# A change to a kernel

A Trainium2 kernel in raw Bass. Each change is traced through the code before it is run; then its result is given, and at the end why.

## The inputs

From the reference program:

~~~python
D_MODEL = 1024
BATCH = 1
SEQ = 256
DEPTH = 1
D_FF = 2816
PLE_DIM = 256
HG_HEADS = 4
HG_KDIM = 128
HG_VDIM = 128
HG_FDIM = HG_HEADS * HG_KDIM
HG_WIDTH = HG_HEADS * HG_VDIM
CHUNK = 64
MLA_HEADS = 4
Q_LORA = 256
KV_LORA = 128
NOPE_DIM = 128
ROPE_DIM = 64
V_DIM = 128
QK_DIM = NOPE_DIM + ROPE_DIM
MLA_WIDTH = MLA_HEADS * V_DIM
QBLOCK = 128
ROPE_THETA = 10000.0
MIX_WIDTH = HG_WIDTH + MLA_WIDTH
IN_SIZES = (HG_FDIM, HG_FDIM, HG_WIDTH, HG_WIDTH, Q_LORA, KV_LORA, ROPE_DIM)
IN_WIDTH = sum(IN_SIZES)
EPS = 1e-6
POOL_GROUPS = 4
POOL_WINDOWS = (2, 4, 8, 16)
POOL_GROUP_W = 128
POOL_W = POOL_GROUPS * POOL_GROUP_W
POOL_OUT_GROUP_W = D_MODEL // POOL_GROUPS
ATTN_HEADS = 16
HEAD_DIM = 64
ATTN_W = ATTN_HEADS * HEAD_DIM
Q_BLOCK = 128
N_BRANCH = 2
IN_W = POOL_W + 3 * ATTN_W + ATTN_HEADS + N_BRANCH * D_MODEL
PEER_HEADS = 8
N_KEYS = 128
N_EXPERTS = N_KEYS * N_KEYS
PEER_HALF = 128
PEER_KEY_DIM = 2 * PEER_HALF
PEER_TOPK = 16
TOK_CHUNK = 128
N_MOD = 6
def setup_inputs(seed=0):
    out = dict(first_inputs(seed))
    for name, value in second_inputs(seed + 1).items():
        if name != "x":
            out[name + "_2"] = value
    return out
def setup_inputs(seed=0):
    import zlib
    import numpy as np
    out = dict(_drawn_inputs(seed))
    spreads = {}
    factors = {'ln_ffn1': 4.16,
     'ln_mix': 2.889,
     'hg_out_norm': 4.942,
     'q_a_norm': 8.0,
     'kv_a_norm': 7.815,
     'ln_ffn2': 5.098,
     'ln_ple': 64.0,
     'norm1_g_2': 4.739,
     'pool_scale_2': 6.008,
     'norm2_g_2': 31.832,
     'final_g_2': 7.905}
    for name, (base, spread) in spreads.items():
        noise = np.random.default_rng([zlib.crc32(name.encode()), seed]).standard_normal(out[name].shape)
        drawn = base * np.exp(spread * noise) if base else spread * noise
        out[name] = __import__('jax').numpy.asarray(drawn.astype(out[name].dtype))
    for name, factor in factors.items():
        out[name] = (out[name] * factor).astype(out[name].dtype)
    return out
~~~

## The kernel

This version passes the check below. Parts that the changes do not touch are left out, as marked.

~~~python
from contextlib import ExitStack
import numpy as np
import concourse.bass as bass
from concourse import mybir
P = 128
T = 256
TB = T // P
D = 1024
C = D // P
FF = 2816
FC = FF // P
FB = FF // T
HH = 4
ROPE = 64
QK = 128 + ROPE
AH = 16
AD = 64
PH = 8
NK = 128
TK = 16
EPS = 1e-6
SLOT = C * T
TILE = SLOT // 2
RAW = 2
TILES = 4
BANKS = 4
# ... lines 27 to 30 left out
SLOTS = 16
GROUP = 4
GROUPS = TK // GROUP
FEW = 4
# ... lines 35 to 41 stand in the diff
I32 = mybir.dt.int32
U32 = mybir.dt.uint32
ALU = mybir.AluOpType
# ... lines 45 to 48 left out
S_IN = S_DOWN1 + C
N_IN = 10
S_OUT = S_IN + N_IN
S_FFN2 = S_OUT + 4
S_DOWN2 = S_FFN2 + 2 * FB
S_PLE = S_DOWN2 + C
S_IN2 = S_PLE + 4
N_IN2 = 22
S_OUT2 = S_IN2 + N_IN2
S_PQ = S_OUT2 + 4
S_END = S_PQ + PH
DOWN_SLOTS = C * FC // (2 * C)
def weight_slot(n):
    return n + (DOWN_SLOTS - C) * ((n >= S_IN) + (n >= S_PLE))
W_END = weight_slot(S_END)
def tiles_after(n):
    for first in (S_DOWN1, S_DOWN2):
        if first <= n < first + C:
            return 2 * weight_slot(first) + -(-FC * (n - first + 1) // C)
    return 2 * weight_slot(n) + 2
def on_vector(tile):
# ... lines 70 to 78 stand in the diff
    mine = on_vector(tile)
    return "low_dve" if mine else "low_pool", sum(on_vector(t) == mine for t in range(tile + 1))
# ... lines 81 to 86 stand in the diff
        out[name] = (at, at + width)
        at += width
    return out, at
VEC, N_VEC = columns([("ffn1", C), ("mix", C), ("ffn2", C), ("ple", C), ("final1", C), ("norm1", C),
                      ("norm2", C), ("pool_scale", C), ("hg_norm", HH), ("q_a", 2), ("kv_a", 1),
                      ("lb", 2 * HH), ("c", C), ("b_mod", 6 * C), ("b_f", 1)])
CON, N_CON = columns([("ident", P), ("swap", ROPE), ("causal", 2 * P), ("iota", TK), ("inv_freq", 1),
# ... lines 94 to 112 left out
def program(nc, a, out):
    with ExitStack() as ctx:
        sems = {}
        def S(name):
            if name not in sems:
                sems[name] = ctx.enter_context(nc.semaphore(name))
            return sems[name]
        def sb(name, shape, dt=F32):
            return ctx.enter_context(nc.sbuf_tensor(name, shape, dt))
        ps = ctx.enter_context(nc.psum_tensor("ps", [P, 8, 512], F32))
        ring = sb("ring", [P, RAW, SLOT])
# ... lines 124 to 126 left out
        keys = sb("keys", [P, 2 * PH, P])
        with nc.sbuf_tensor("rows_l", [P, 2 * D], F32) as rows_l:
# ... lines 129 to 132 left out
        sq = sb("sq", [P, C, T])
        ones = sb("ones", [P, P])
        zeros = sb("zeros", [P, P])
        pT = sb("pT", [P, 2, T])
        eps = sb("eps", [P, 2])
        mod = sb("mod", [P, 6 * C])
        coef = sb("coef", [P, 4 * C])
        silu = sb("silu", [P, 2, T])
        lb = sb("lb", [P, 8, HH])
        sin = sb("sin", [ROPE, T])
        with nc.sbuf_tensor("rows_s", [P, 2 * D], F32) as rows_s:
# ... lines 144 to 147 left out
        rstd = sb("rstd", [P, 2, T])
        rinv = sb("rinv", [P, 2 * TB])
        with nc.sbuf_tensor("rows_w", [P, 4, 2 * D], F32) as rows_w:
# ... lines 151 to 156 stand in the diff
            pass
        gh = sb("gh", [P, FC, T], F32R)
# ... lines 159 to 166 left out
        def heads(ap, n):
            return ap.rearrange("p (h t) -> p h t", h=n)
        def V(name, j=0, n=1):
            lo = VEC[name][0] + j
            return vec[:, lo:lo + n]
        def K(name, rows=P):
            lo, hi = CON[name]
            return con[0:rows, lo:hi]
        ident = K("ident")
# ... lines 176 to 215 left out
        qT = heads(e["qT"], 4)
        h2 = e["h2"].rearrange("p (b n) -> p b n", b=TB)
        gtrow, fgrow = small[:, PH * 512:PH * 512 + D], e["qT"]
        gtb = inv_count[:, :, :].rearrange("p g t -> p (g t)").rearrange("p (c t) -> p c t", c=C)
        rows_a = heads(e["rows"], 6)
        out_rows = h[:, :, :].rearrange("p c t -> p (c t)").rearrange("p (b n) -> p b n", b=TB)
        scores = small[:, 0:PH * 512].rearrange("p (h b n) -> p h b n", h=PH, b=TB)
        squares = scores[:, 0:4, 0, :]
        def pair(r):
            return ps[:, r, :].rearrange("p (t n) -> p t n", t=2)
        def prob_columns(pr, i):
            hd = i % 4
# ... lines 228 to 248 stand in the diff
        def unit(j):
            few = e["few"][:, j % FEW * 96:(j % FEW + 1) * 96]
            return {"expo": few[:, 0:16], "total": few[:, 16:17], "less": few[:, 17:18], "inv": few[:, 18:19],
                    "dots": few[:, 32:48], "act": few[:, 48:64], "w": few[:, 64:80], "index": few[:, 80:96].bitcast(U32),
# ... lines 253 to 260 left out
        def _(sp):
            def row(src, at):
                return src[at, :, :] if isinstance(at, int) else src[bass.ds(at, 1), :, :].rearrange("a p n -> p (a n)")
            def load(slot, turn=0):
                r, src = slot % RAW, row(a["w"], turn + slot)
                if slot >= RAW:
                    for t in range(2):
                        name, n = low_part(2 * (slot - RAW) + t)
                        sp.wait_ge(S(name), turn + n)
                        if not isinstance(turn, int):
                            sp.sem_inc(S("sp_waited"), 1)
                sp.dma_start(ring[:, r, :], src).then_inc(S(f"landed{r}"), 16)
            def load_mod(j, turn=0):
                r, src = j % MOD_RING, row(a["wmod"], turn + j)
                if j >= MOD_RING or not isinstance(turn, int):
                    sp.wait_ge(S("mod_summed"), turn + (j - MOD_RING + 1))
                sp.dma_start(wm[:, r, :, :].rearrange("p k n -> p (k n)"), src
                             ).then_inc(S(f"mod_landed{r}"), 16)
            def load_later(i):
# ... lines 280 to 288 left out
                if i == 5:
                    sp.dma_start(wf[:, :, :], a["wf"]).then_inc(S("small_landed"), 16)
                    sp.dma_start(pT[:, :, :], a["p"]).then_inc(S("p_landed"), 16)
                if i == 6:
                    sp.dma_start(keys[:, :, :], a["keys"]).then_inc(S("small_landed"), 16)
# ... lines 294 to 312 left out
            for half in range(2):
                at = slice(half * C // 2, (half + 1) * C // 2)
                sp.dma_start(h[:, at, :], a["x"][:, at, :]).then_inc(S(f"x_landed{half}"), 16)
            load(0)
            load(1)
            swiglu(0, 0)
            for slot in range(weight_slot(S_IN) + RAW, weight_slot(S_FFN2) + RAW):
# ... lines 320 to 327 stand in the diff
            sp.dma_start(out[P:T, 0:512], out_rows[:, 1, 0:512]).then_inc(S("stored"), 16)
            sp.wait_ge(S("stored"), 16 * 3)
        @block.tensor
        def _(pe):
            mm = nc.tensor.matmul
            def bank(n, turn=0):
                if n >= BANKS:
                    pe.wait_ge(S("banks_freed"), turn + (n - BANKS + 1))
                return n % BANKS
# ... lines 337 to 340 left out
            def features(n, turn=0, split_at=None, between=None, halves=(0, 1)):
                r = bank(n, turn)
                for t in halves:
                    tile = 2 * weight_slot(n) + t
                    hi, lo = split_tile(tile, turn)
                    to = pair(r)[:, t, :]
                    for k in range(C):
                        if split_at is not None and t == 0:
                            pe.wait_ge(S("high_x"), split_at * C + k + 1)
                        mm(to, hi[:, k, :], nh[:, k, :], start=(k == 0), stop=False)
                        mm(to, lo[:, k, :], nh[:, k, :], start=False, stop=False)
                    for k in range(C):
                        if split_at is not None and t == 0:
                            pe.wait_ge(S("low_x"), split_at * C + k + 1)
                        last = mm(to, hi[:, k, :], nl[:, k, :], start=False, stop=(k == C - 1))
                    last.then_inc(S("tiles_done"), 1)
                    if between and t == 0:
                        between()
            def tokens(n):
# ... lines 360 to 364 left out
                hi, lo = (w[:, at:at + 2, :].rearrange("p t (k n) -> p t k n", k=C) for w in (whi, wlo))
                for b in range(TB):
                    for k in range(C):
                        cols = slice(b * P, (b + 1) * P)
# ... lines 369 to 372 left out
                last.then_inc(S("tiles_done"), 2)
# ... lines 374 to 380 left out
            def keep_busy(n, bank):
                for _ in range(n):
                    mm(ps[:, bank, 3 * P:4 * P], ones[:, :], ones[:, :], start=True, stop=True, skip_group_check=True)
# ... lines 384 to 404 left out
            def swiglu(n, mod, blocks_before, m, split_at):
# ... lines 406 to 417 left out
                for j in range(C):
                    r = bank(first + j)
                    to = ps[:, r, 0:T]
                    for k in range(FC):
# ... lines 422 to 425 left out
                        if at % C == 0:
                            hi, lo = split_tile(tile)
# ... lines 428 to 431 left out
                        if w == C - 1:
                            last.then_inc(S("tiles_done"), 1)
# ... lines 434 to 449 left out
            def plain_spread():
                pe.wait_ge(S("plain_inverted"), 1)
                for b in range(TB):
# ... lines 453 to 459 stand in the diff
                        extra(j)
                    if j >= 1:
                        for c in (2 * j - 2, 2 * j - 1):
                            square_sum(m, c)
                            if plain:
# ... lines 465 to 471 stand in the diff
                    plain_sum(C - 1)
                else:
                    keep_busy(3, bank=(slot + 2) % BANKS)
# ... lines 475 to 482 left out
            def turn_probs(n, at):
                probs, inverse = at["pr"], at["dg"]
                pe.wait_ge(S("inverses"), 2 * n + 1)
                for hd in range(4):
                    cols = slice(hd * P, (hd + 1) * P)
# ... lines 488 to 495 left out
            def values(n, value):
# ... lines 497 to 501 left out
                last.then_inc(S("attended"), 1)
# ... lines 503 to 605 left out
            for hd in range(HH):
                to = ps[:, hd // 2, (hd % 2) * T:(hd % 2 + 1) * T]
                cols = slice(hd * P, (hd + 1) * P)
# ... lines 609 to 617 left out
            def mla_score(hd, b, to):
                at, upto = slice(b * P, (b + 1) * P), (b + 1) * P
                mm(to, qn[:, hd, at], kn[:, hd, 0:upto], start=True, stop=False)
                return mm(to, rot[0:ROPE, hd, at], rot[0:ROPE, HH, 0:upto], start=False, stop=True)
            def mla_value(hd):
                to = ps[:, 5 + hd // 2, (hd % 2) * T:(hd % 2 + 1) * T]
                pt = m["prT"]
                cols = slice(hd * P, (hd + 1) * P)
# ... lines 626 to 664 left out
            def fa_score(group):
                def score(hd, b, to):
                    head = 4 * group + hd
                    return mm(to, qp[:, head, b * P:(b + 1) * P], kp[:, head, 0:(b + 1) * P], start=True, stop=True)
                return score
            def fa_value(group):
                def value(hd):
                    head = 4 * group + hd
                    rows = slice((hd % 2) * AD, (hd % 2 + 1) * AD)
                    to = ps[rows, 4, (hd // 2) * T:(hd // 2 + 1) * T]
                    pt, cols = s["prT"], slice(head * AD, (head + 1) * AD)
# ... lines 676 to 702 left out
            pe.wait_ge(S("banks_freed"), S_IN2 + 8)
# ... lines 704 to 729 left out
            features(slot + 9, halves=(0,))
            pool_product(2)
            features(slot + 9, halves=(1,))
# ... lines 733 to 742 stand in the diff
                                  keys[:, 2 * hd + p, :], start=True, stop=True)
                last.then_inc(S("key_scores"), 1)
# ... lines 745 to 777 stand in the diff
                    for c in range(C):
# ... lines 779 to 802 stand in the diff
            own = Chain(act, S("act_own"), S("act_waited"))
            act.dma_start(vec[:, :], a["vec"]).then_inc(S("vec_landed"), 16)
# ... lines 805 to 807 left out
            def square(m, c):
                if m == 0:
                    act.wait_ge(S(f"x_landed{c // (C // 2)}"), 16)
                else:
                    n = {1: S_DOWN1, 2: S_OUT, 3: S_DOWN2, 4: S_PLE, 5: S_OUT2}[m] + (c if m in (1, 3) else c // 2)
                    product(n)
                    act.wait_ge(S("banks_freed"), n + 1)
# ... lines 815 to 817 left out
                fn(sq[:, c, :], h[:, c, :], ACT.Square, scale=scale).then_inc(S("squared"), 1)
            def plain_square(c):
                fn(ga[:, c, :], h[:, c, :], ACT.Square).then_inc(S("plain_squared"), 1)
            def load_root():
                fn(std[:, 1, 4:5], eps[:, 0:1], ACT.Sqrt)
            def root(m):
                act.wait_ge(S("sum_ready"), m + 1)
# ... lines 825 to 836 stand in the diff
                slot = tile // 2
                if tile % 2 == 0:
                    act.wait_ge(S(f"landed{slot % RAW}"), turn * (16 // RAW) + 16 * (slot // RAW + 1))
                if tile >= TILES:
                    act.wait_ge(S("tiles_done"), turn * 2 + (tile - TILES + 1))
                at = (tile % 2) * TILE
                fn(whi[:, tile % TILES, :], ring[:, slot % RAW, at:at + TILE], ACT.Copy).then_inc(S("high_w"), 1)
# ... lines 844 to 850 stand in the diff
                highs(tiles_after(n) + TILES, turn)
                act.wait_ge(S("tiles_done"), turn * 2 + tiles_after(n))
            def high_x(c, x=sq):
                fn(nh[:, c, :], x[:, c, :], ACT.Copy).then_inc(S("high_x"), 1)
# ... lines 855 to 867 left out
            def bounds_exp():
                act.wait_ge(S("lb_shifted"), 1)
                fn(lb[:, 2:4, :], lb[:, 0:2, :], ACT.Exp).then_inc(S("lb_exp"), 1)
# ... lines 871 to 874 left out
            def gate(n, b, before, turn=0):
# ... lines 876 to 878 left out
                fn(silu[:, :, :], pair(n % BANKS), ACT.Silu).then_inc(S("silu_ready"), 1)
                product(n + 1, turn)
                act.wait_ge(S("banks_freed"), turn + n + 2)
                fn(gh[:, 2 * b:2 * b + 2, :] if isinstance(b, int) else gh[:, bass.ds(b * 2, 2), :],
                   silu[:, :, :], ACT.Copy).then_inc(S("high_gu"), 1)
# ... lines 884 to 956 left out
            fn(ostd[:, :, :].rearrange("p h t -> p (h t)"), ps[:, 2:4, :].rearrange("p b n -> p (b n)"), ACT.Sqrt,
               bias=eps[:, 0:1], scale=1.0 / P).then_inc(S("hg_std"), 1)
# ... lines 959 to 1065 left out
            turned = 0
            def gate_exp(j):
                u = unit(j)
                act.wait_ge(S("chosen"), j + 1)
                fn(u["expo"], u["vals"][:, 32:48], ACT.Exp, bias=u["less"], accum_out=u["total"]
                   ).then_inc(S("gates_exp"), 1)
# ... lines 1072 to 1101 stand in the diff
                fn(u["act"][:, first:first + size], u["dots"][:, first:first + size], ACT.Gelu
                   ).then_inc(S("gelu_ready"), 1)
                act.wait_ge(S("weights"), j * GROUPS + q + 1)
                for k in range(first, first + size):
                    g = j * TK + k
                    if g >= DIAGS:
                        act.wait_ge(S("weighed"), g - DIAGS + 1)
                    fn(diagonal(g), ident, ACT.Copy, scale=u["w"][:, k:k + 1]).then_inc(S("diagonals"), 1)
            def finish(b):
                if b == 1:
                    fn(lb[:, 7, 3:4], eps[:, 0:1], ACT.Sqrt)
                for x in range(2):
                    at = slice(x * 512, (x + 1) * 512)
                    act.wait_ge(S("summed"), 2 * b + x + 1)
                    fn(squares[:, 2 * x:2 * x + 2, :], out_rows[:, b, at].rearrange("p (k n) -> p k n", k=2), ACT.Square,
                       accum_out=lb[:, 4 + b, x:x + 1]
                       ).then_inc(S("squares_summed"), 1)
                act.wait_ge(S("squares_summed"), 2 * b + 2)
# ... lines 1120 to 1128 stand in the diff
                    gate_exp(j + AHEAD)
                if j == PH + 1:
                    finish(0)
# ... lines 1132 to 1134 left out
            fn(out_rows[:, 1, 512:D], e["junk"][:, 512:D], ACT.Copy, scale=lb[:, 7, 1:2]).then_inc(S("second_ready"), 1)
            act.wait_ge(S("second_ready"), 1)
            act.dma_start(out[P:T, 512:D], out_rows[:, 1, 512:D]).then_inc(S("stored"), 16)
        @block.vector
        def _(dve):
            v = nc.vector
            own = Chain(dve, S("dve_own"), S("dve_waited"))
            def cols(ap, n):
# ... lines 1143 to 1145 left out
            def inverse_std(m):
                dve.wait_ge(S("std_ready"), m + 1)
                v.reciprocal(rinv[:, 0:TB], std[:, 0, 0:TB]).then_inc(S("root_inverted"), 1)
            def scaled(m, gain, to, sem):
# ... lines 1150 to 1153 left out
            def norm(m, gain, to, sem):
                inverse_std(m)
                scaled(m, gain, to, sem)
# ... lines 1157 to 1163 stand in the diff
            def product(n, turn=0):
                lows(tiles_after(n) + TILES, turn)
                dve.wait_ge(S("tiles_done"), turn * 2 + tiles_after(n))
            def low_x(at, x=sq):
                for c in range(C):
                    dve.wait_ge(S("high_x"), at * C + c + 1)
                    v.tensor_tensor(nl[:, c, :], x[:, c, :], nh[:, c, :].bitcast(F32), ALU.subtract
                                    ).then_inc(S("low_x"), 1)
            def low_shifted(at, first):
                for c in range(C):
                    dve.wait_ge(S("high_x"), at * C + c + 1)
                    v.scalar_tensor_tensor(nl[:, c, :], sq[:, c, :], mod[:, first + c:first + c + 1],
                                           nh[:, c, :].bitcast(F32), ALU.add, ALU.subtract).then_inc(S("low_x"), 1)
# ... lines 1177 to 1182 left out
            def angles(part):
                if part == 0:
                    rows = V("lb", 0, 2 * HH).rearrange("p (r h) -> p r h", r=2)
                    own(v.tensor_tensor(lb[:, 4, :], rows[:, 0, :], rows[:, 1, :], ALU.max))
                    v.tensor_tensor(lb[:, 0:2, :], rows, over(lb[:, 4, :], 2), ALU.subtract).then_inc(S("lb_shifted"), 1)
# ... lines 1188 to 1268 left out
            raw = heads(m["b1"], HH)
# ... lines 1270 to 1285 left out
            def widen(n):
                z = 2 ** n
                src, dst = m[f"b{n % 2}"], m[f"b{(n + 1) % 2}"]
                blocks = HH * T // z
# ... lines 1290 to 1420 left out
            def attended(group):
# ... lines 1422 to 1470 left out
            for j in range(4):
                product(S_OUT2 + j)
                for t in range(2):
                    c = 2 * j + t
                    ins = v.scalar_tensor_tensor(h[:, c, :], pair((S_OUT2 + j) % BANKS)[:, t, :],
# ... lines 1476 to 1482 stand in the diff
            work, index = e["wk"], e["sel"].bitcast(U32)
            cand = work[:, 0:256]
            def top16(values, to_values, to_index, spare):
                own(v.max(to_values[:, 0:8], values))
                v.max_index(to_index[:, 0:8], to_values[:, 0:8], values)
                own(v.match_replace(spare, to_values[:, 0:8], values, NEG))
                own(v.max(to_values[:, 8:16], spare))
# ... lines 1490 to 1496 stand in the diff
                u = unit(j)
                own(v.tensor_copy(work[:, 512:544], index))
                own(v.tensor_tensor(cand.rearrange("p (i j) -> p i j", i=TK), cols(u["vals"][:, 0:TK], TK),
                                    over(u["vals"][:, TK:2 * TK], TK), ALU.add))
                top16(cand, u["vals"][:, 32:48], index[:, 0:16], work[:, 256:512])
                v.tensor_scalar(u["less"], u["vals"][:, 32:33], -1.0, None, ALU.mult).then_inc(S("chosen"), 1)
            def choose_experts(j):
# ... lines 1504 to 1512 left out
                if j >= FEW:
                    dve.wait_ge(S("weighed"), (j - FEW + 1) * TK)
                v.scalar_tensor_tensor(unit(j)["index"], work[:, 576:592], float(NK), work[:, 592:608],
                                       ALU.mult, ALU.add).then_inc(S("indices"), 1)
            def choose(j, part):
# ... lines 1518 to 1521 left out
                elif part == 2:
                    choose_pairs(j)
                else:
                    choose_experts(j)
            def dots(j, first, size):
# ... lines 1527 to 1533 stand in the diff
            def weigh(j, q, first, size):
                u, at = unit(j), slice(first, first + size)
                if q == 0:
                    dve.wait_ge(S("gates_exp"), j + 1)
                    own(v.reciprocal(u["inv"], u["total"]))
                dve.wait_ge(S("gelu_ready"), j * GROUPS + q + 1)
                v.scalar_tensor_tensor(u["w"][:, at], u["act"][:, at], u["inv"], u["expo"][:, at], ALU.mult, ALU.mult
                                       ).then_inc(S("weights"), 1)
            def total(b):
                for x in range(2):
                    at = slice(x * 512, (x + 1) * 512)
                    if x == 0:
                        dve.wait_ge(S("half_weighed"), (b + 1) * PH)
                    else:
                        dve.wait_ge(S("weighed"), (b + 1) * PH * TK)
# ... lines 1549 to 1561 left out
            def scaled_last():
                for x in range(2):
                    at = slice(x * 512, (x + 1) * 512)
                    own(v.tensor_tensor(e["junk"][:, at], out_rows[:, 1, at], fgrow[:, at], ALU.mult))
                    dve.sem_inc(S("gained"), 1)
                inverse(1)
# ... lines 1568 to 1600 stand in the diff
                    dve.wait_ge(S("turned_copied"), 6)
                    dve.wait_ge(S("residual_turned"), 1)
                    dve.wait_ge(S("final_landed"), 16)
                    total(0)
                if j == PH + 2:
# ... lines 1606 to 1609 left out
        def _(pool):
# ... lines 1611 to 1615 left out
            g.memset(ones[:, :], 1.0).then_inc(S("constants"), 2)
            def split(n, upto):
                for tile in range(2 * weight_slot(n), 2 * weight_slot(upto)):
                    if not on_vector(tile):
                        low(g, pool, tile).then_inc(S("low_pool"), 1)
# ... lines 1621 to 1628 left out
            pool.wait_ge(S("tiles_done"), tiles_after(S_IN - 1))
# ... lines 1630 to 1633 left out
            pool.wait_ge(S("tiles_done"), tiles_after(S_PLE - 1))
# ... lines 1635 to 1645 left out
            pool.wait_ge(S("banks_freed"), S_IN2 + 14)
            t0 = 16
            n = S_IN2 + 16
            for dst, src, first, lag in ((s1, up, 0, 1), (s2, s1, 1, 2), (s4, s2, 1, 4), (s8, s4, 1, 8)):
# ... lines 1650 to 1652 left out
                if lag in (2, 8):
                    split(n, n + 1)
                    n += 1
            for k, src in enumerate((s1, s2, s4, s8)):
# ... lines 1657 to 1684 stand in the diff
TURN = (6.28125, 0.0019350051879882812, 3.01991598e-07)
TURN_INV = float(1.0 / (2.0 * np.pi))
HALF_TURN = 3.1415925
ROUND = float(1.5 * 2 ** 23)
def constants():
    con = np.zeros((P, N_CON), np.float32)
    def put(name, value, rows=P):
# ... lines 1692 to 1694 left out
    half = ROPE // 2
# ... lines 1696 to 1704 left out
    rows = np.arange(P) % 64
# ... lines 1706 to 1717 left out
def kernel(**inputs):
# ... lines 1719 to 1726 left out
    def blocks(w):
        k, n = w.shape[0] // P, w.shape[1] // P
        return w.reshape(k, P, n, P).transpose(2, 0, 1, 3).reshape(n * k, P, P)
# ... lines 1730 to 1779 left out
~~~

## The check

Each version is built for the chip and then run in the instruction-level simulator with its race detector on. The run must end, and the outputs must be finite and agree with the reference within bounds. A version can fail by a data race, a semaphore race, a deadlock, NaN or inf, wrong values, a read of memory that it has not written, or a refusal by the build. The simulator fills memory that was never written with NaN and refuses most reads of bytes that still belong to an earlier tile.

## Change 1, to the kernel above

~~~diff
--- before.py
+++ after.py
@@ -35,7 +35,6 @@
 DIAGS = 8
 UNITS = PH * TB
 ARENA = 18608
-Q_POOL = 3
 AHEAD = 2
 F32 = mybir.dt.float32
 F32R = mybir.dt.float32r
@@ -70,9 +69,7 @@
     n = tile // 2
     if weight_slot(S_IN2 + 2) <= n < weight_slot(S_OUT2 + 2):
         return True
-    if n >= weight_slot(S_PQ + Q_POOL):
-        return True
-    busy = any(weight_slot(lo) <= n < weight_slot(hi) for lo, hi in ((S_IN + 2, S_OUT + 2), (S_OUT2 + 2, S_END)))
+    busy = any(weight_slot(lo) <= n < weight_slot(hi) for lo, hi in ((S_IN + 2, S_OUT + 2), (S_OUT2 + 2, S_PQ)))
     busy = busy or n in (weight_slot(S_DOWN1) + 2, weight_slot(S_DOWN2) + 2)
     return tile % 2 == 0 and not busy
 def low_part(tile):
@@ -81,6 +78,26 @@
 def pick_groups(j):
     sizes = [GROUP] * GROUPS if j < UNITS - 1 else [GROUP, 2, 2, 2, 2, 1, 1, 1, 1]
     return [(q, sum(sizes[:q]), size) for q, size in enumerate(sizes)]
+def tensor_order():
+    def weighs(first, upto):
+        return [("weigh", g) for g in range(first, upto)]
+    def queries(first, upto):
+        return [("query", hd) for hd in range(first, upto)]
+    return (queries(0, 4) + weighs(0, 8) + queries(4, 5) + weighs(8, 12) + queries(5, 6) + weighs(12, 16)
+            + queries(6, 7) + weighs(16, 24) + queries(7, 8) + weighs(24, UNITS * TK))
+def query_home(hd):
+    return 6 + hd if hd < RAW else hd - RAW
+def row_homes():
+    homes = [(buffer, None) for buffer in range(PH, SLOTS)]
+    for step, n in tensor_order():
+        homes.append((query_home(n), ("queried", n + 2)) if step == "query" else (homes[n][0], ("weighed", n + 1)))
+    return homes[:UNITS * TK]
+HOMES = row_homes()
+LOOPED = 2
+assert all(HOMES[g][0] == HOMES[g - TK][0] for g in range((LOOPED + 1) * TK, UNITS * TK))
+def rows_landed(g):
+    buffer = HOMES[g][0]
+    return f"landed_rows{buffer}", 16 * sum(b == buffer for b, _ in HOMES[:g + 1])
 def columns(widths):
     at, out = 0, {}
     for name, width in widths:
@@ -151,6 +168,8 @@
             pass
         whi = sb("whi", [P, TILES, TILE], F32R)
         wlo = sb("wlo", [P, TILES, TILE], F32R)
+        with nc.sbuf_tensor("rows_x", [P, 2, 2 * D], F32) as rows_x:
+            pass
         nh = sb("nh", [P, C, T], F32R)
         nl = sb("nl", [P, C, T], F32R)
         with nc.sbuf_tensor("arena", [P, ARENA], F32) as arena:
@@ -228,21 +247,18 @@
             return pr[:, hd * P:(hd + 1) * P] if i < 4 else pr[:, 512 + hd * T:512 + (hd + 1) * T]
         def blocks(ap):
             return ap.rearrange("p (k n) -> p k n", k=C)
-        def expert_rows(g):
-            s = g % SLOTS
+        def buffer(s):
             if s < 6:
                 return rows_a[:, s, :]
-            if s == 6:
-                return sq[:, :, :].rearrange("p c t -> p (c t)")
-            if s < 9:
-                return (rows_s, rows_l)[s - 7][:, :]
-            last = W_END - 1
-            if s in (9, 12):
-                return ring[:, (last - (s == 9)) % RAW, :]
-            if s < 15:
-                n = (last - (s < 12)) % (TILES // 2)
-                return rows_w[:, n + (s in (11, 14)) * (TILES // 2), :]
-            return keys[:, :, :].rearrange("p n k -> p (n k)")
+            if s < 8:
+                return ring[:, (weight_slot(S_PQ) + s - 6) % RAW, :]
+            if s < 12:
+                return rows_w[:, s - 8, :]
+            if s < 14:
+                return rows_x[:, s - 12, :]
+            return (rows_s, rows_l)[s - 14][:, :]
+        def expert_rows(g):
+            return buffer(HOMES[g][0])
         def diagonal(g):
             home = (silu, pT)[g % DIAGS // 4][:, :, :].rearrange("p c t -> p (c t)")
             return home[:, g % 4 * P:(g % 4 + 1) * P]
@@ -320,8 +336,19 @@
                 load(slot)
             sp.wait_ge(S("tiles_done"), tiles_after(S_OUT))
             swiglu(weight_slot(S_FFN2), MODS // 2)
-            for slot in range(weight_slot(S_PLE) + RAW, W_END):
+            for slot in range(weight_slot(S_PLE) + RAW, weight_slot(S_PQ)):
                 load(slot)
+            def load_query(hd):
+                sp.dma_start(buffer(query_home(hd)), row(a["w"], weight_slot(S_PQ + hd))
+                             ).then_inc(S(f"query_landed{hd}"), 16)
+            sp.wait_ge(S("attended"), 5)
+            sp.wait_ge(S("low_x"), 7 * C)
+            for hd in range(RAW, 2 * RAW):
+                load_query(hd)
+            for hd in range(RAW):
+                load(weight_slot(S_PQ + hd))
+            for hd in range(2 * RAW, PH):
+                load_query(hd)
             sp.wait_ge(S("out_ready"), 1)
             sp.dma_start(out[0:P, :], out_rows[:, 0, :]).then_inc(S("stored"), 16)
             sp.wait_ge(S("out_ready"), 2)
@@ -453,7 +480,10 @@
                     last = mm(ps[:, 7, T + b * P:T + (b + 1) * P], rinv[:, TB + b:TB + b + 1].to_broadcast([P, P]), ident,
                               start=True, stop=True, skip_group_check=True)
                 last.then_inc(S("plain_spread"), 1)
-            def residual(slot, split_at, m, extra=None, plain=False):
+            def open_sums(bank):
+                mm(ps[:, bank, 0:T], zeros[:, :], ones[:, :].unsqueeze(1).to_broadcast([P, TB, P]), start=True,
+                   stop=False, skip_group_check=True)
+            def residual(slot, split_at, m, extra=None, plain=False, opened=()):
                 for j in range(4):
                     features(slot + j, split_at=None if j else split_at)
                     if extra:
@@ -465,7 +495,12 @@
                                 plain_sum(c)
                 square_sum(m, C - 2)
                 square_sum(m, C - 1)
-                keep_busy(3, bank=(slot + 2) % BANKS)
+                if opened:
+                    bank(slot + 4)
+                    for r in opened:
+                        open_sums(r)
+                else:
+                    keep_busy(3, bank=(slot + 2) % BANKS)
                 spread(m)
                 if plain:
                     plain_sum(C - 2)
@@ -733,10 +768,47 @@
             pool_product(3)
             pe.wait_ge(S("pool_read"), 3)
             fa_values(3)
-            residual(S_OUT2, 6, 5)
+            first_banks = (S_PQ % BANKS, 5)
+            residual(S_OUT2, 6, 5, opened=first_banks)
+            def query_weights(hd):
+                if hd < RAW:
+                    slot = weight_slot(S_PQ + hd)
+                    pe.wait_ge(S(f"landed{slot % RAW}"), 16 * (slot // RAW + 1))
+                else:
+                    pe.wait_ge(S(f"query_landed{hd}"), 16)
+                raw = buffer(query_home(hd))
+                return [blocks(raw[:, t * TILE:(t + 1) * TILE]) for t in range(2)]
+            def first_scores(b):
+                pe.wait_ge(S("queries_copied"), b + 1)
+                for p in range(2):
+                    last = mm(ps[:, 6 + b, p * P:(p + 1) * P], qT[:, p, b * P:(b + 1) * P], keys[:, p, :],
+                              start=True, stop=True)
+                last.then_inc(S("key_scores"), 1)
+            def first_query():
+                w = query_weights(0)
+                for b in range(TB):
+                    cols = slice(b * P, (b + 1) * P)
+                    for k in range(C):
+                        if b == 0:
+                            pe.wait_ge(S("shifted"), C + k + 1)
+                        for t in range(2):
+                            last = mm(ps[:, first_banks[b], t * P:(t + 1) * P], w[t][:, k, :], sq[:, k, cols],
+                                      start=False, stop=(k == C - 1), skip_group_check=True)
+                        if b == 1 and k == 1:
+                            first_scores(0)
+                    last.then_inc(S("queried"), 1)
+            def query(hd, between):
+                w = query_weights(hd)
+                r = bank(S_PQ + hd)
+                for t in range(2):
+                    for k in range(C):
+                        last = mm(pair(r)[:, t, :], w[t][:, k, :], sq[:, k, :], start=(k == 0), stop=(k == C - 1))
+                    if t == 0:
+                        between()
+                last.then_inc(S("queried"), 1)
             def key_scores(hd):
                 r = (S_PQ + hd) % BANKS
-                pe.wait_ge(S("queries_copied"), hd + 1)
+                pe.wait_ge(S("queries_copied"), hd + 2)
                 for b in range(TB):
                     for p in range(2):
                         last = mm(ps[:, r, (2 * b + p) * P:(2 * b + p + 1) * P], qT[:, hd % 2 * 2 + p, b * P:(b + 1) * P],
@@ -745,33 +817,18 @@
             turned = 0
             def turn_around(src, n):
                 nonlocal turned
-                if n == 0:
-                    pe.wait_ge(S("shifted"), 2 * C)
-                if turned >= 2:
+                if turned == 0:
+                    pe.wait_ge(S("first_copied"), 1)
+                elif turned == 1:
+                    pe.wait_ge(S("banks_freed"), S_PQ + 1)
+                else:
                     pe.wait_ge(S("turned_copied"), turned - 1)
                 b, half = n // 2, n % 2
                 for c in range(4):
-                    last = nc.tensor.transpose(ps[:, 5 + turned % 2, c * P:(c + 1) * P],
+                    last = nc.tensor.transpose(ps[:, 6 + turned % 2, c * P:(c + 1) * P],
                                                src[:, half * 4 + c, b * P:(b + 1) * P], ident)
                 last.then_inc(S("turned"), 1)
                 turned += 1
-            features(S_PQ, split_at=7)
-            key_scores(0)
-            for n in range(4):
-                turn_around(sq, n)
-            for hd in range(1, PH):
-                features(S_PQ + hd, between=(lambda: key_scores(hd - 1)) if hd >= 2 else None)
-                if hd == 3:
-                    pe.wait_ge(S("gate_columns"), 1)
-                    for n in range(2):
-                        if turned >= 2:
-                            pe.wait_ge(S("turned_copied"), turned - 1)
-                        for c in range(4):
-                            last = nc.tensor.transpose(ps[:, 5 + turned % 2, c * P:(c + 1) * P],
-                                                       gtb[:, n * 4 + c, :], ident)
-                        last.then_inc(S("turned"), 1)
-                        turned += 1
-            key_scores(PH - 1)
             def turn_residual():
                 pe.wait_ge(S("banks_freed"), S_END)
                 for b in range(TB):
@@ -779,24 +836,43 @@
                         last = nc.tensor.transpose(ps[:, 2 * b + c // 4, (c % 4) * P:(c % 4 + 1) * P],
                                                    h[:, c, b * P:(b + 1) * P], ident)
                 last.then_inc(S("residual_turned"), 1)
-            pe.wait_ge(S("turned_copied"), 6)
+            def weigh(acc, j, k, rows, first=False):
+                pe.wait_ge(S("diagonals"), j * TK + (k + 1))
+                half = mm(ps[:, acc, :], diagonal(k), rows[:, D:D + 512], start=first, stop=False,
+                          skip_group_check=True)
+                if k == TK - 1:
+                    half.then_inc(S("half_weighed"), 1)
+                mm(ps[:, acc + 1, :], diagonal(k), rows[:, D + 512:2 * D], start=first, stop=False,
+                   skip_group_check=True).then_inc(S("weighed"), 1)
             def weigh_unit(acc, j, opens=False):
                 for k in range(TK):
-                    rows, first = expert_rows(k), opens and k == 0
-                    pe.wait_ge(S("diagonals"), j * TK + (k + 1))
-                    half = mm(ps[:, acc, :], diagonal(k), rows[:, D:D + 512], start=first, stop=False,
-                              skip_group_check=True)
-                    if k == TK - 1:
-                        half.then_inc(S("half_weighed"), 1)
-                    mm(ps[:, acc + 1, :], diagonal(k), rows[:, D + 512:2 * D], start=first, stop=False,
-                       skip_group_check=True).then_inc(S("weighed"), 1)
+                    weigh(acc, j, k, expert_rows(LOOPED * TK + k), opens and k == 0)
             assert TK % SLOTS == 0 and TK % DIAGS == 0
-            for b in range(TB):
-                weigh_unit(4 + 2 * b, b * PH, opens=True)
-                if b == 0:
-                    turn_residual()
-                with pe.Fori(b * PH + 1, (b + 1) * PH) as j:
-                    weigh_unit(4 + 2 * b, j)
+            first_query()
+            for step, n in tensor_order():
+                if step == "weigh" and n < LOOPED * TK:
+                    weigh(4, n // TK, n % TK, expert_rows(n), n == 0)
+                    if n == 27:
+                        key_scores(PH - 1)
+                if step == "query" and n == 1:
+                    query(1, lambda: first_scores(1))
+                    for part in range(2):
+                        turn_around(sq, part)
+                    pe.wait_ge(S("gate_columns"), 1)
+                    for part in range(2):
+                        turn_around(gtb, part)
+                if step == "query" and n >= 2:
+                    query(n, lambda: key_scores(n - 1))
+                    if n == 2:
+                        for part in range(2, 4):
+                            turn_around(sq, part)
+            turn_residual()
+            pe.wait_ge(S("turned_copied"), 6)
+            with pe.Fori(LOOPED, PH) as j:
+                weigh_unit(4, j)
+            weigh_unit(6, PH, opens=True)
+            with pe.Fori(PH + 1, 2 * PH) as j:
+                weigh_unit(6, j)
         @block.scalar
         def _(act):
             fn = nc.scalar.activation
@@ -825,12 +901,14 @@
                 fn(std[:, 0, 0:TB], ps[:, 4, 0:T:P], ACT.Sqrt, bias=eps[:, 1:2] if m == 4 else eps[:, 0:1], scale=1.0 / D
                    ).then_inc(S("std_ready"), 1)
             def shift(k, first):
+                for c in range(C if k == 0 else 0):
+                    act.wait_ge(S("scaled"), c + 1)
+                    fn(nh[:, c, :], sq[:, c, :], ACT.Identity, bias=mod[:, first + c:first + c + 1]
+                       ).then_inc(S("high_x"), 1)
+                if k == 0:
+                    act.wait_ge(S("low_x"), 6 * C)
                 for c in range(C):
                     act.wait_ge(S("scaled"), k * C + c + 1)
-                    fn(nh[:, c, :], sq[:, c, :], ACT.Identity, bias=mod[:, first + c:first + c + 1]
-                       ).then_inc(S("high_x"), 1)
-                act.wait_ge(S("low_x"), (6 + 2 * k) * C)
-                for c in range(C):
                     fn(sq[:, c, :], sq[:, c, :], ACT.Identity, bias=mod[:, first + c:first + c + 1]
                        ).then_inc(S("shifted"), 1)
             def high(tile, turn=0):
@@ -844,7 +922,7 @@
             tile = 0
             def highs(n, turn=0):
                 nonlocal tile
-                while tile < min(n, 2 * W_END):
+                while tile < min(n, 2 * weight_slot(S_PQ)):
                     high(tile, turn)
                     tile += 1
             def product(n, turn=0):
@@ -1072,30 +1150,24 @@
             def turned_out(to):
                 nonlocal turned
                 act.wait_ge(S("turned"), turned + 1)
-                fn(to, ps[:, 5 + turned % 2, :], ACT.Copy).then_inc(S("turned_copied"), 1)
+                fn(to, ps[:, 6 + turned % 2, :], ACT.Copy).then_inc(S("turned_copied"), 1)
                 turned += 1
-            for hd in range(PH):
-                r = (S_PQ + hd) % BANKS
-                act.wait_ge(S("tiles_done"), tiles_after(S_PQ + hd))
-                if hd == 0:
-                    act.wait_ge(S("banks_freed"), S_PQ)
+            def first_out(b):
+                act.wait_ge(S("queried"), b + 1)
+                fn(qT[:, 0:2, b * P:(b + 1) * P], heads(ps[:, (S_PQ % BANKS, 5)[b], 0:T], 2), ACT.Copy
+                   ).then_inc(S("queries_copied"), 1)
+                act.wait_ge(S("key_scores"), b + 1)
+                fn(scores[:, 0, b, :], ps[:, 6 + b, 0:T], ACT.Copy).then_inc(S(("first_copied", "banks_freed")[b]), 1)
+            def query_out(hd):
+                act.wait_ge(S("queried"), hd + 2)
                 if hd >= 2:
-                    act.wait_ge(S("key_scores"), hd - 1)
-                fn(qT[:, hd % 2 * 2:hd % 2 * 2 + 2, :], pair(r), ACT.Copy).then_inc(S("queries_copied"), 1)
-                product(S_PQ + hd)
-                if hd == 3:
-                    for n in range(2):
-                        turned_out(gtrow[:, n * 512:(n + 1) * 512])
-                act.wait_ge(S("key_scores"), hd + 1)
-                fn(scores[:, hd, :, :].rearrange("p b n -> p (b n)"), ps[:, r, :], ACT.Copy
+                    act.wait_ge(S("key_scores"), hd)
+                fn(qT[:, hd % 2 * 2:hd % 2 * 2 + 2, :], pair((S_PQ + hd) % BANKS), ACT.Copy
+                   ).then_inc(S("queries_copied"), 1)
+            def scores_out(hd):
+                act.wait_ge(S("key_scores"), hd + 2)
+                fn(scores[:, hd, :, :].rearrange("p b n -> p (b n)"), ps[:, (S_PQ + hd) % BANKS, :], ACT.Copy
                    ).then_inc(S("banks_freed"), 1)
-                if hd == 0:
-                    for n in range(4):
-                        turned_out(h2[:, n // 2, (n % 2) * 512:(n % 2 + 1) * 512])
-                if hd == 5:
-                    for j in range(AHEAD):
-                        gate_exp(j)
-                    fn(lb[:, 7, 3:4], eps[:, 0:1], ACT.Gelu)
             def activate(j, q, first, size):
                 u = unit(j)
                 act.wait_ge(S("dotted"), j * TK + first + size)
@@ -1120,9 +1192,45 @@
                 act.wait_ge(S("first_half"), b + 1)
                 fn(lb[:, 6 + b, 0:1], lb[:, 4 + b, 1:2], ACT.Sqrt, bias=lb[:, 6 + b, 2:3], scale=1.0 / D
                    ).then_inc(S("last_std"), 1)
+            act.wait_ge(S("banks_freed"), S_PQ)
+            first_out(0)
+            first_out(1)
+            query_out(1)
+            for n in range(2):
+                turned_out(h2[:, 0, n * 512:(n + 1) * 512])
+            for n in range(2):
+                turned_out(gtrow[:, n * 512:(n + 1) * 512])
+            scores_out(1)
+            gate_exp(0)
+            query_out(2)
+            for n in range(2):
+                turned_out(h2[:, 1, n * 512:(n + 1) * 512])
+            scores_out(2)
+            gate_exp(1)
+            fn(lb[:, 7, 3:4], eps[:, 0:1], ACT.Gelu)
+            activate(0, 0, 0, GROUP)
+            query_out(3)
+            activate(0, 1, GROUP, GROUP)
+            scores_out(3)
+            activate(0, 2, 2 * GROUP, GROUP)
+            query_out(4)
+            scores_out(4)
+            activate(0, 3, 3 * GROUP, GROUP)
+            gate_exp(2)
+            query_out(5)
+            scores_out(5)
+            activate(1, 0, 0, GROUP)
+            activate(1, 1, GROUP, GROUP)
+            query_out(6)
+            activate(1, 2, 2 * GROUP, GROUP)
+            scores_out(6)
+            query_out(7)
+            scores_out(7)
             act.dma_start(fgrow, a["final_g"].partition_broadcast(P).rearrange("p a t -> p (a t)")
                           ).then_inc(S("final_landed"), 16)
-            for j in range(UNITS):
+            activate(1, 3, 3 * GROUP, GROUP)
+            gate_exp(3)
+            for j in range(LOOPED, UNITS):
                 for q, first, size in pick_groups(j):
                     activate(j, q, first, size)
                 if j + AHEAD < UNITS:
@@ -1157,7 +1265,7 @@
             tile = 0
             def lows(n, turn=0):
                 nonlocal tile
-                while tile < min(n, 2 * W_END):
+                while tile < min(n, 2 * weight_slot(S_PQ)):
                     if on_vector(tile):
                         low(v, dve, tile, turn).then_inc(S("low_dve"), 1)
                     tile += 1
@@ -1476,7 +1584,6 @@
                                                  mod[:, 2 * C + c:2 * C + c + 1], h[:, c, :], ALU.mult, ALU.add)
                 ins.then_inc(S("banks_freed"), 1)
             modulated_norm(5, V("norm2", 0, C), 4 * C)
-            low_shifted(7, 3 * C)
             v.tensor_tensor(gtb, cols(mod[:, 5 * C:6 * C], P),
                             ones[:, :].unsqueeze(1).to_broadcast([P, C, P]), ALU.mult).then_inc(S("gate_columns"), 1)
             iota = K("iota")
@@ -1490,7 +1597,10 @@
                 own(v.max_index(to_index[:, 8:16], to_values[:, 8:16], spare))
             def choose_keys(j, p):
                 head, b = j % PH, j // PH
-                dve.wait_ge(S("banks_freed"), S_PQ + head + 1)
+                if j == 0:
+                    dve.wait_ge(S("first_copied"), 1)
+                else:
+                    dve.wait_ge(S("banks_freed"), S_PQ + head + 1)
                 top16(scores[:, head, b, p * NK:(p + 1) * NK], unit(j)["vals"][:, p * 16:(p + 1) * 16],
                       index[:, p * 16:(p + 1) * 16], work[:, 256:256 + NK])
             def choose_pairs(j):
@@ -1527,7 +1637,8 @@
                 u = unit(j)
                 for k in range(first, first + size):
                     g = j * TK + k
-                    dve.wait_ge(S(f"landed_rows{g % SLOTS}"), 16 * (g // SLOTS + 1))
+                    landed, n = rows_landed(g)
+                    dve.wait_ge(S(landed), n)
                     own(v.tensor_tensor_reduce(out=e["junk"], in0=expert_rows(g)[:, 0:D], in1=h2[:, j // PH, :], scale=1.0,
                                                scalar=0.0, op0=ALU.mult, op1=ALU.add, accum_out=u["dots"][:, k:k + 1]))
                     dve.sem_inc(S("dotted"), 1)
@@ -1568,33 +1679,26 @@
                 dve.sem_inc(S("inverted"), 1)
                 v.tensor_scalar(out_rows[:, 1, 0:512], e["junk"][:, 0:512], lb[:, 7, 1:2], None, ALU.mult
                                 ).then_inc(S("out_ready"), 1)
-            def query_lows(n):
-                lows(2 * weight_slot(S_PQ + n) + 2)
             for part in range(GROUPS):
                 choose(0, part)
-            query_lows(3)
             choose(1, 0)
             choose(1, 1)
             choose(1, 2)
-            query_lows(4)
+            dve.wait_ge(S("turned_copied"), 2)
+            dots(0, 0, GROUP)
+            weigh(0, 0, 0, GROUP)
             choose(1, 3)
-            dve.wait_ge(S("turned_copied"), 4)
-            dots(0, 0, 2)
-            query_lows(5)
-            dots(0, 2, 2)
-            query_lows(6)
+            dots(0, GROUP, GROUP)
+            weigh(0, 1, GROUP, GROUP)
             choose(AHEAD, 0)
             choose(AHEAD, 1)
-            query_lows(7)
-            dots(0, GROUP, 2 * GROUP)
-            weigh(0, 0, 0, GROUP)
-            weigh(0, 1, GROUP, GROUP)
             for j in range(UNITS):
+                if j == PH:
+                    dve.wait_ge(S("turned_copied"), 6)
                 for q, first, size in pick_groups(j):
                     if j == 0 and q < 2:
                         continue
-                    if j > 0 or q > 2:
-                        dots(j, first, size)
+                    dots(j, first, size)
                     choose(j + AHEAD, q)
                     weigh(j, q, first, size)
                 if j == PH + 1:
@@ -1657,28 +1761,19 @@
                 own(g.tensor_tensor(pooled[:, k, :], src[:, 0, t0:t0 + T], inv_count[:, k, :], ALU.mult))
             split(n, n + 1)
             g.tensor_tensor(pooled[:, :, :], pooled[:, :, :], up[:, :, t0:t0 + T], ALU.subtract).then_inc(S("pooled"), 1)
-            split(n + 1, S_PQ + Q_POOL)
+            split(n + 1, S_PQ)
             def fetch(j, k):
                 g = j * TK + k
                 if k == 0:
                     pool.wait_ge(S("indices"), j + 1)
-                if g == 6:
+                home, freed = HOMES[g]
+                if freed:
+                    pool.wait_ge(S(freed[0]), freed[1])
+                if home == SLOTS - 1 and not freed:
                     pool.wait_ge(S("turned"), 4)
-                if g == 8:
-                    pool.wait_ge(S("turned"), 6)
-                if g in (9, 12):
-                    name, n = low_part(2 * (W_END - 2 + (g == 12)) + 1)
-                    pool.wait_ge(S(name), n)
-                if g in (10, 13):
-                    pool.wait_ge(S("tiles_done"), 2 * (W_END - (g == 10)))
-                if g == 15:
-                    pool.wait_ge(S("key_scores"), PH)
-                if g >= SLOTS:
-                    pool.wait_ge(S("weighed"), g - SLOTS + 1)
-                g_rows = expert_rows(g)
-                nc.gpsimd.indirect_dma_start(g_rows, None, a["expert_uv"],
+                nc.gpsimd.indirect_dma_start(buffer(home), None, a["expert_uv"],
                                              bass.IndirectOffsetOnAxis(ap=unit(j)["index"][:, k:k + 1], axis=0)
-                                             ).then_inc(S(f"landed_rows{g % SLOTS}"), 16)
+                                             ).then_inc(S(f"landed_rows{home}"), 16)
             for j in range(UNITS):
                 for k in range(TK):
                     fetch(j, k)
~~~

### Trace

1. The hunks in order:
   - Constants: `Q_POOL` goes. `on_vector` ends its busy range at `S_PQ`. `tensor_order`, `query_home`, `HOMES` and `rows_landed` are new.
   - SBUF: `rows_x` overlays `nh` and `nl`. `buffer(s)` renumbers the 16 row homes.
   - SP: loads of the query weights into `rows_a` and the ring, with `query_landed*`.
   - PE: `open_sums` on two banks, queries in plain fp32, `queried`, first scores in banks 6 and 7, transposes in 6 and 7, and interleaved weighing.
   - ACT: `shift` without high parts for k=1, `first_out`, `query_out`, `scores_out`, and an unrolled order.
   - DVE: no `low_shifted(7)`, no query lows, an earlier `dots`, new landed counts.
   - Pool: `split` ends at `S_PQ`; gather waits come from `HOMES`.

2. `HOMES` by hand. g 0..7 take buffers 8..15 with no wait. Queries 0..3 then append 6, 7, 0, 1 for g 8..11, waiting `queried` 2, 3, 4, 5. Weighs 0..7 append 8..15 for g 12..19. Query 4 gives g 20 buffer 2 (`queried` 6). Weighs 8..11 give g 21..24 buffers 6, 7, 0, 1. g 25 is 3, g 26..29 are 8..11, g 30 is 4, g 31..38 are 12, 13, 14, 15, 2, 6, 7, 0, and g 39 is 5. From g 40 each entry copies g-16, so the assertion from 48 holds. The loop's `expert_rows(LOOPED * TK + k)` names the same homes for units 2..15. In steady state g waits `weighed` g-15, which is the release of its predecessor.

3. Does `queried` match? `first_query` increments twice, then each query once, so query n completes at n+2, as `HOMES` says. `rows_landed` counts gathers per buffer, and query DMAs use other semaphores. Two gathers to one buffer cannot overlap, since the second waits for a weighing that follows the first's landing. This closes.

4. Is any buffer overwritten too early? Buffers 8..13 are `whi`, `wlo`, `nh`, `nl` and have only the `indices` wait. `indices` 1 needs `first_copied`, which needs `first_scores(0)`, issued after all features of `S_OUT2`. PE matmuls complete in program order by the Trainium skill's tensor engine page. `highs` and `lows` are capped at `2 * weight_slot(S_PQ)`, and the k=1 writes of `nh` and `nl` are gone. `sq` and `keys` are no longer gather targets. Buffer 15, `rows_l`, waits `turned` 4. The new turn order is sq, sq, gtb, gtb, so 4 covers both reads of `gtb`, assuming that the old wait of 6 guarded `inv_count` there. The overlay's lines are left out.

5. Query loads. With C=8 and FB=11, and the visible chain starting from the two FFN halves, `S_PQ` is 104 and its weight slot 110. `buffer(6)` is ring 0 and `load` writes 110 % 2 = 0; PE waits `landed0` at 16*56, the formula ACT used. `load` waits the low parts of the two preceding slots. `rows_a` receives weights after `attended` 5 and `low_x` 7*C. `residual(S_OUT2, 6, 5)` consumes low parts 6*C+1..7*C, so the projection input has been split by then. The arena offsets are left out; printed users `s["prT"]`, `qp`, `kp` are read before those values finish.

6. Accumulation in the first query. `open_sums` writes zero over columns 0:256 of banks 0 and 5 with `start=True`. All later matmuls there use `start=False`, so the interleaved t groups add onto zero and no second clear breaks them. The PSUM page states that a second open group's `first_mm` would clear bits; none occurs. Bank 0 is guarded by `bank(slot + 4)`, meaning `banks_freed` S_OUT2+1. The fp32 operands match `zeros`, `ones`, ring, `sq` and `keys`. The zero fill of `zeros` and the bank of `spread` are in left-out lines.

7. PSUM sharing. ACT reads bank 0 after `queried` 1 while PE works in bank 5. `first_scores(0)` goes to bank 6 after `queries_copied` 1. `turn_around` waits `first_copied` for bank 6 and `banks_freed` S_PQ+1 for bank 7, then `turned_copied` turned-1. Weighing opens banks 4 and 5 only after diagonal 1, long after `first_out(1)` read bank 5. `key_scores(hd)` writes the query's own bank after `queries_copied` hd+2, the value that `query_out(hd)` reaches. Unit 8 opens bank 6 after `turned_copied` 6. No unordered pair appears.

8. Can the engines lock? PE: first query, query 1 with `first_scores(1)`, four turns, query 2 with `key_scores(1)`, two turns, query 3 with `key_scores(2)`, weighs 0..7. ACT: both `first_out`, `query_out(1)`, four turned copies, `scores_out(1)` needing count 3 from query 2. DVE then finishes `choose(1, 2)`, and `gate_exp(1)` can follow `scores_out(2)`. `activate(0,0)` and `(0,1)` precede `scores_out(3)`, which needs query 4 after weigh 7. `activate(0,2)` precedes `scores_out(4)`, which needs query 5 after weigh 11. `activate(0,3)` precedes `query_out(6)` and `scores_out(5)`, which need query 6 after weigh 15.

9. The tail: `activate(1,0)` and `(1,1)` feed weighs 16..23, then query 7 and `scores_out(6)`. `activate(1,2)` comes earlier still and feeds weighs 24..27, whose end issues `key_scores(7)`, needed by `scores_out(7)`. Its row g 25 waits `queried` 7, met by query 5. Row g 30 waits `queried` 8 and g 39 waits 9; neither query depends on those rows. `gate_exp(2)` needs `chosen` 3, which DVE gives before `weigh(0,2)`. Bank reuse by query 7 waits `banks_freed` S_PQ+4, given by `scores_out(3)`. No cycle.

10. Are operands in `qT` and `h2` kept? `query_out(2)` waits `key_scores` 2, both first scores, before refilling slots 0:2; query 3 waits 3. `fgrow` overwrites `qT` after `scores_out(7)`. `dots` for unit 0 waits `turned_copied` 2, both halves of `h2` block 0; unit 8 waits 6. `choose(8)` uses `banks_freed` S_PQ+1, given after the second block's copy. `turn_residual` waits S_END before reusing banks 0..3.

11. `shift(1)` now only rewrites `sq` in place after `scaled`. PE waits `shifted` C+k+1 per block, so the first query reads finished data. Plain fp32 weights replace the split product, so the values keep or gain precision. The 3-D broadcast operand in `open_sums` has 256 columns against 256 outputs; the Trainium skill does not say how the builder compares ranks.

12. Nothing followed to a failure. The riskiest new access is the early SP write of query weights into `rows_a`, closed by `sp.wait_ge(S("low_x"), 7 * C)` with `attended` 5; next is the gather into `rows_l` behind `turned` 4. The forecast is a pass, with residual doubt over hidden overlays.

Verdict before the run: it passes the check (chance of passing: 77 in 100).

### Result

The version passed the check. It also gave the right result on a Trainium2 chip.

## Why change 1 passed

A near version deadlocked:

~~~text
DeadlockException: Deadlock detected!
simulate(): machine quiescent with 61 timeline(s) still parked — deadlock:
  core 0 I-11928: parked on SemWait { wait: SyncWait { sync_type: semaphore, id: 173, ant_name: Some("weighed"), wait_mode: sem_ge_imm, wait_value: Some(1), wait_reg: None }, receive_overhead_ns: 8 }
  core 0 I-484: parked on SemWait { wait: SyncWait { sync_type: semaphore, id: 121, ant_name: Some("out_ready"), wait_mode: sem_ge_imm, wait_value: Some(1), wait_reg: None }, receive_overhead_ns: 0 }
[cut]
~~~

From that version to this one:

~~~diff
--- before.py
+++ after.py
@@ -1684,8 +1684,8 @@
             choose(1, 0)
             choose(1, 1)
+            choose(1, 2)
             dve.wait_ge(S("turned_copied"), 2)
             dots(0, 0, GROUP)
             weigh(0, 0, 0, GROUP)
-            choose(1, 2)
             choose(1, 3)
             dots(0, GROUP, GROUP)
~~~

One place that breaks is the new start-up order between the vector and scalar queues. The scalar queue issues `gate_exp(1)` before `activate(0, 0, 0, GROUP)`, and `gate_exp(1)` begins with `act.wait_ge(S("chosen"), j + 1)`, that is `chosen` 2. That increment comes from `choose_pairs(1)`, called as `choose(1, 2)`. The vector queue's `weigh(0, 0, 0, GROUP)` waits `gelu_ready` 1, which `activate(0, 0, 0, GROUP)` supplies. So `choose(1, 2)` must stand before `weigh(0, 0, 0, GROUP)`, as it does here.

The near version issues it after. The vector queue then holds `choose(1, 2)` behind `gelu_ready` 1, while the scalar queue holds that gelu behind `chosen` 2. No diagonal is made and nothing is weighed. The message's wait on `weighed` 1 is likely the Pool queue's fetch of g 12, whose entry in `HOMES` is `("weighed", 1)`; the `out_ready` wait is the output store starving downstream. The two waits that close the cycle are not among the printed lines; they follow from the code.

The rule is the code's: each engine runs its queue in order, so an increment must not sit behind a wait that depends on it. The passing run and the chip run confirm this order.

The trace in hindsight. Step 8 decided it, but only partly: it says the vector engine "finishes `choose(1, 2)`" before `gate_exp(1)`, and never tests that call against `weigh(0, 0, 0, GROUP)`, where the near version locked.

Step 5, "`load` waits the low parts of the two preceding slots": each `load` waits two tiles of one slot, so slot 110 waits for slot 108.

Step 6, "All later matmuls there use `start=False`": `query(4)` reopens bank 0, and the first weighing reopens bank 5, both with start true.

Step 12 ranked the `rows_a` write riskiest and left out the queue order, which the near run shows can lock. Steps 4, 5 and 6 rested on left-out lines for the `inv_count` overlay, the arena and `zeros`; the pass settles those doubts for this version, as it does step 11's broadcast.

To carry over. When a change interleaves two engines' queues by hand, list for each wait the increment that meets it and check that neither queue holds that increment behind a wait on the other that depends on it, down to single calls such as `choose(1, 2)` before `weigh(0, 0, 0, GROUP)`.
